# A change to a kernel

A Trainium2 kernel in Tile. Each change is traced through the code before it is run; then its result is given, and at the end why.

## The inputs

From the reference program:

~~~python
D_MODEL = 1024
BATCH = 1
SEQ = 2048
DEPTH = 1
ATTN_HEADS = 8
KV_HEADS = 2
Q_PER_KV = ATTN_HEADS // KV_HEADS
HEAD_DIM = 64
D_ATTN = ATTN_HEADS * HEAD_DIM
D_KV = KV_HEADS * HEAD_DIM
WINDOW = 128
BLOCK = 128
NUM_BUCKETS = 32
MAX_DISTANCE = 128
D_SSM = 512
SSM_GROUP = 16
N_SSM_GROUPS = D_SSM // SSM_GROUP
SSM_STATE = 64
N_DIRS = 2
N_BRANCHES = 2
EPS = 1e-6
NEG_INF = -1e30
D_IN = D_ATTN + 2 * D_KV + D_ATTN + 2 * D_SSM + N_BRANCHES * D_MODEL
SPLITS = (D_ATTN,
          D_ATTN + D_KV,
          D_ATTN + 2 * D_KV,
          2 * D_ATTN + 2 * D_KV,
          2 * D_ATTN + 2 * D_KV + D_SSM,
          2 * D_ATTN + 2 * D_KV + 2 * D_SSM)
kernel_name = "hybrid_gated_swa_s5_block"
_drawn_inputs = setup_inputs
def setup_inputs(seed: int = 0) -> dict:
    key = jax.random.key(seed)
    ks = jax.random.split(key, 24)
    nrm = lambda k, shape, scale: jax.random.normal(k, shape, jnp.float32) * scale
    L, G, P, C = DEPTH, N_SSM_GROUPS, SSM_STATE, SSM_GROUP
    a_im_init = math.pi * jnp.arange(P, dtype=jnp.float32)
    return {
        "x": nrm(ks[0], (BATCH, SEQ, D_MODEL), 1.0),
        "norm_gain": 1.0 + nrm(ks[1], (L, D_MODEL), 0.02),
        "w_in": nrm(ks[2], (L, D_MODEL, D_IN), D_MODEL ** -0.5),
        "b_gate": nrm(ks[3], (L, N_BRANCHES * D_MODEL), 0.02),
        "attn_sink": nrm(ks[4], (L, ATTN_HEADS), 0.5),
        "rel_bias_table": nrm(ks[5], (NUM_BUCKETS, ATTN_HEADS), 0.5),
        "ssm_a_re": -0.5 + nrm(ks[6], (L, N_DIRS, G, P), 0.01),
        "ssm_a_im": a_im_init + nrm(ks[7], (L, N_DIRS, G, P), 0.01),
        "ssm_log_dt": jax.random.uniform(ks[8], (L, N_DIRS, G), jnp.float32,
                                         math.log(1e-3), math.log(1e-1)),
        "ssm_b_re": nrm(ks[9], (L, N_DIRS, G, P, C), (2 * C) ** -0.5),
        "ssm_b_im": nrm(ks[10], (L, N_DIRS, G, P, C), (2 * C) ** -0.5),
        "ssm_c_re": nrm(ks[11], (L, N_DIRS, G, C, P), (2 * P) ** -0.5),
        "ssm_c_im": nrm(ks[12], (L, N_DIRS, G, C, P), (2 * P) ** -0.5),
        "ssm_d": nrm(ks[13], (L, D_SSM), 1.0),
        "w_glu": nrm(ks[14], (L, D_SSM, D_SSM), D_SSM ** -0.5),
        "b_glu": nrm(ks[15], (L, D_SSM), 0.02),
        "w_branch_attn": nrm(ks[16], (L, D_ATTN, D_MODEL), D_ATTN ** -0.5),
        "w_branch_ssm": nrm(ks[17], (L, D_SSM, D_MODEL), D_SSM ** -0.5),
        "w_out": nrm(ks[18], (L, D_MODEL, D_MODEL), D_MODEL ** -0.5),
        "final_norm_gain": 1.0 + nrm(ks[19], (D_MODEL,), 0.02),
    }
def setup_inputs(seed=0):
    import zlib
    import numpy as np
    out = dict(_drawn_inputs(seed))
    spreads = {}
    factors = {'norm_gain': 8.0,
     'b_gate': 21.74,
     'attn_sink': 8.0,
     'rel_bias_table': 3.25,
     'ssm_a_re': 64.0,
     'ssm_a_im': 46.2,
     'ssm_log_dt': 46.528,
     'ssm_b_re': 64.0,
     'ssm_b_im': 64.0,
     'ssm_c_re': 64.0,
     'ssm_c_im': 63.936,
     'b_glu': 40.097,
     'final_norm_gain': 8.044}
    for name, (base, spread) in spreads.items():
        noise = np.random.default_rng([zlib.crc32(name.encode()), seed]).standard_normal(out[name].shape)
        drawn = base * np.exp(spread * noise) if base else spread * noise
        out[name] = __import__('jax').numpy.asarray(drawn.astype(out[name].dtype))
    for name, factor in factors.items():
        out[name] = (out[name] * factor).astype(out[name].dtype)
    return out
~~~

## The kernel

This version passes the check below. Parts that the changes do not touch are left out, as marked.

~~~python
from contextlib import ExitStack
import concourse.bass as bass
import concourse.tile as tile
from concourse import mybir
from concourse._compat import with_exitstack
F32 = mybir.dt.float32
F32R = mybir.dt.float32r
I32 = mybir.dt.int32
BF16 = mybir.dt.bfloat16
AF = mybir.ActivationFunctionType
ALU = mybir.AluOpType
AX = mybir.AxisListType
PSUM = bass.MemoryType.PSUM
DRAM = bass.MemoryType.DRAM
S = 2048
D = 1024
KD = 8
BLK = 512
NBLK = 4
COL_Q, COL_K, COL_V, COL_ZA, COL_U, COL_ZS, COL_G = 0, 512, 640, 768, 1280, 1792, 2304
G, P, C, T = 32, 64, 16, 8
M = S // T
GB = 4
# ... lines 24 to 26 left out
WLAG = 2
WOP = 1
GELU_Q = 0.044715 ** 0.5
SCAN_SLOT = 0.994
FIRST = 1.711
LAG = 3
@with_exitstack
def kernel_body(
    ctx: ExitStack,
    tc: tile.TileContext,
    x, norm_gain, w_in, b_gate, attn_sink, rel_bias_table, ssm_a_re, ssm_a_im,
    ssm_log_dt, ssm_b_re, ssm_b_im, ssm_c_re, ssm_c_im, ssm_d, w_glu, b_glu,
    w_branch_attn, w_branch_ssm, w_out, final_norm_gain,
    c_ident, c_bucket, c_mask, c_eye,
    out,
    dbg=None,
):
    nc = tc.nc
    V, A, Q, PE = nc.vector, nc.scalar, nc.gpsimd, nc.tensor
# ... lines 46 to 48 left out
    dram = ctx.enter_context(tc.tile_pool(name="dram", bufs=1, space=DRAM))
    def scratch(name, shape):
        if dbg and name in dbg:
            return dbg[name]
        return dram.tile(shape, F32, name=name)
    uS = scratch("uS", [512, T, M])
    yS = scratch("yS", [512, T, M])
    qS = scratch("qS", [512, S])
    kS = scratch("kS", [128, S])
    vS = scratch("vS", [S, 128])
    zaS = scratch("zaS", [512, S])
    zsS = scratch("zsS", [512, S])
    gS = scratch("gS", [2048, S])
    aS = scratch("aS", [512, S])
    sS = scratch("sS", [512, S])
    bS = scratch("bS", [8, 512])
    zS = scratch("zS", [G // GB, 128, 15 * C])
    hS = scratch("hS", [2, 128, KD, BLK])
    const = ctx.enter_context(tc.tile_pool(name="const", bufs=1))
    wp = ctx.enter_context(tc.tile_pool(name="wp", bufs=1))
    h_pool = ctx.enter_context(ExitStack())
    stg = h_pool.enter_context(tc.tile_pool(name="stg", bufs=4))
    ps = ctx.enter_context(tc.tile_pool(name="ps", bufs=1, space=PSUM))
    PSB = {"pj": 3, "s1": 2, "s2": 2, "s3": 1}
    def bank(tag):
        return ps.tile([128, 512], F32, tag=tag, name=tag, bufs=PSB[tag])
    stores = []
    def store(dst, src):
        stores.append((1, dst, src))
    def flush(all_=False):
        keep = []
        for n, d, s in stores:
            if n <= 0 or all_:
                A.dma_start(out=d, in_=s)
            else:
                keep.append((n - 1, d, s))
        stores[:] = keep
    HALF = "half"
    sides = []
    laters = []
    def later(n, f):
        laters.append((n, f))
    def tick():
        flush()
        due = [f for n, f in laters if n <= 1]
        laters[:] = [(n - 1, f) for n, f in laters if n > 1]
        for f in due:
            f()
        turn()
    def turn():
        for sd in sides:
            if sd["done"]:
                continue
            sd["credit"] += 0.5 * sd["rate"]
            while sd["credit"] > 0.0:
                try:
                    sd["credit"] -= 0.5 if next(sd["gen"]) is HALF else 1.0
                except StopIteration:
                    sd["done"] = True
                    break
    def add_side(gen, rate=1.0):
        sd = {"gen": gen, "rate": rate, "credit": 0.0, "done": False}
        sides.append(sd)
        return sd
    def tick_side(sd):
        next(sd["gen"], None)
    def drain(sd):
        while not sd["done"]:
            tick()
    wraw = {}
    def load_w(key, src, kt, cols, tag="raw", bufs=2):
        r = wp.tile([128, KD, 128], F32, tag=tag, name="raw", bufs=bufs)
        v = r.rearrange("p k c -> p (k c)")[:, 0:kt * cols].rearrange("p (k c) -> p k c", k=kt)
        nc.sync.dma_start(out=v, in_=src.rearrange("(k p) c -> p k c", p=128))
        wraw[key] = v
    def split_w(key, kt, cols, tag="w", bufs=3, eng=Q):
        r = wraw.pop(key)
        res = []
        for nm in ("h", "l"):
            t = wp.tile([128, KD, 128], F32R, tag=tag + nm, name=tag + nm, bufs=bufs)
            res.append(t.rearrange("p k c -> p (k c)")[:, 0:kt * cols].rearrange("p (k c) -> p k c", k=kt))
        A.activation(res[0], r, AF.Copy)
        eng.tensor_tensor(res[1], r, res[0].bitcast(F32), ALU.subtract)
        return res
    witems = []
    wsplit = []
    wpos = {"load": 0, "split": 0, "lag": WLAG}
    def wload_to(i):
        while wpos["load"] <= min(i, len(witems) - 1):
            r = wp.tile([128, KD, 128], F32, tag="raw", name="raw", bufs=2)
            it = witems[wpos["load"]]
            k0 = 0
            if it[0] == "h":
                nc.sync.dma_start(out=r.rearrange("p k c -> p (k c)").rearrange("p (k c) -> p k c", k=2),
                                  in_=hS[it[1], :, it[2]:it[2] + 2])
            elif it[0] == "wo":
                wo_load(0, it[1], r.rearrange("p k c -> p (k c)").rearrange("p (k c) -> p k c", k=2))
            for src in it[:0 if it[0] in ("wo", "h") else len(it)]:
                kt = src.shape[0] // 128
                nc.sync.dma_start(out=r[:, k0:k0 + kt], in_=src.rearrange("(k p) c -> p k c", p=128))
                k0 += kt
            wraw[wpos["load"]] = r
            wpos["load"] += 1
    def wsplit_next():
        j = wpos["split"]
        wload_to(j)
        it = witems[j]
        if it[0] == "h":
            h_split(it[1], it[2], wraw.pop(j).rearrange("p k c -> p (k c)").rearrange("p (k c) -> p k c", k=2))
        elif it[0] == "wo":
            wo_split(0, it[1], wraw.pop(j).rearrange("p k c -> p (k c)").rearrange("p (k c) -> p k c", k=2), V)
        else:
            wsplit.append(split_w(j, KD, 128, eng=V if j == wpos["glu"] else Q))
        wpos["split"] += 1
        if wpos["lag"]:
            later(wpos["lag"], lambda: wload_to(j + 2))
        else:
            wload_to(j + 2)
    def wnext(ahead=1):
        wahead(1 + ahead)
        return wsplit.pop(0)
    def wahead(n):
        while len(wsplit) < n and wpos["split"] < len(witems):
            wsplit_next()
    def wpre():
        wload_to(1)
        wsplit_next()
    def mm3(pt, w, r, kt, start=True, stop=True):
        for k in range(kt):
            PE.matmul(pt, w[0][:, k], r[0][:, k], start=start and k == 0, stop=False)
            PE.matmul(pt, w[0][:, k], r[1][:, k], start=False, stop=False)
            PE.matmul(pt, w[1][:, k], r[0][:, k], start=False, stop=stop and k == kt - 1)
            if k == 3 and kt == KD:
                tick()
            elif k % 4 == 1:
                turn()
    ident = const.tile([128, 128], F32, name="ident")
    A.dma_start(out=ident, in_=c_ident)
    mhalf = const.tile([128, 4], F32, name="mhalf")
    V.memset(mhalf, -0.5)
    ngain = const.tile([128, KD], F32, name="ngain")
    A.dma_start(out=ngain, in_=norm_gain[0].rearrange("(k p) -> p k", p=128))
    hp = h_pool.enter_context(tc.tile_pool(name="hp", bufs=2))
    hblk = {}
    xt = {}
    def load_x(pool, b, tiles=range(4)):
        for i in tiles:
            t = pool.tile([128, D], F32, tag="x", name="x", bufs=8)
            nc.sync.dma_start(out=t, in_=x[b * BLK + i * 128:b * BLK + (i + 1) * 128, :])
            xt[b, i] = t
    def square(pool, b, i, ss):
        junk = pool.tile([128, D], BF16, tag="junk", name="junk", bufs=1)
        A.activation(junk, xt[b, i], AF.Square, accum_out=ss[:, i:i + 1])
    def stat(ss, rs, sl):
        V.tensor_scalar(rs[:, sl], ss[:, sl], 1.0 / D, 1e-6, ALU.mult, ALU.add)
        Q.tensor_tensor(rs[:, sl], rs[:, sl], mhalf[:, sl], ALU.pow)
    def make_h(pool, b):
        ss = pool.tile([128, 4], F32, tag="ss", name="ss", bufs=2)
        rs = pool.tile([128, 4], F32, tag="rs", name="rs", bufs=2)
# ... lines 208 to 216 left out
        hh = hp.tile([128, KD, BLK], F32R, tag="hh", name="hh")
        hl = hp.tile([128, KD, BLK], F32R, tag="hl", name="hl")
# ... lines 219 to 226 left out
        for i in range(4):
            xt.pop((b, i))
    bg2 = const.tile([128, 16], F32, name="bg2")
    def load_bg2():
        A.dma_start(out=bg2, in_=b_gate[0].rearrange("(k p) -> p k", p=128))
        Q.tensor_scalar(bg2, bg2, 0.5, 1.0, ALU.mult, ALU.mult)
    def proj(kind, e, b, w):
        pt = bank("pj")
        mm3(pt, w, hblk[b], KD)
        evac(kind, e, b, pt)
    def start(pool, keys, wsplit, wt):
        ss = pool.tile([128, 4], F32, tag="ss", name="ss", bufs=2)
        rs = pool.tile([128, 4], F32, tag="rs", name="rs", bufs=2)
        def sq(i):
            square(pool, 0, i, ss)
            stat(ss, rs, slice(i, i + 1))
        def scale(i):
            V.tensor_scalar_mul(xt[0, i], xt[0, i], rs[:, i:i + 1])
        sq(0)
        sq(1)
        scale(0)
        wsplit(keys[0])
        scale(1)
        hh = hp.tile([128, KD, BLK], F32R, tag="hh", name="hh")
        hl = hp.tile([128, KD, BLK], F32R, tag="hl", name="hl")
        hblk[0] = (hh, hl)
        pts = [bank("pj") for _ in keys]
        HB = BLK // 2
        def hk(k, c):
            pt = bank(("s1", "s2")[k % 2])[:, 0:HB]
            for i in range(2):
                PE.transpose(pt[:, i * 128:(i + 1) * 128], xt[0, c * 2 + i][:, k * 128:(k + 1) * 128], ident)
            cs = slice(c * HB, (c + 1) * HB)
            A.activation(hh[:, k, cs], pt, AF.Copy, scale=ngain[:, k:k + 1])
            V.scalar_tensor_tensor(hl[:, k, cs], pt, ngain[:, k:k + 1], hh[:, k, cs].bitcast(F32), ALU.mult, ALU.subtract)
        def mm(i, c, k, wi, hi):
            cs = slice(c * HB, (c + 1) * HB)
            PE.matmul(
                pts[i][:, cs], wt[keys[i]][wi][:, k], hblk[0][hi][:, k, cs], start=k == 0 and wi == 0 and hi == 0,
                stop=k == KD - 1 and wi == 1,
            )
        for j in range(KD + LAG):
            if j < KD:
                hk(j, 0)
            if j == 2:
                sq(2)
            elif j == 5:
                sq(3)
                scale(2)
            elif j == 7:
                scale(3)
            if j >= LAG:
# ... lines 279 to 304 left out
        for i in range(4):
            xt.pop((0, i))
    def evac(kind, e, b, pt):
        tok = slice(b * BLK, (b + 1) * BLK)
        st = stg.tile([128, BLK], F32, tag="st", name="st")
        row = slice(e * 128, (e + 1) * 128)
        if kind == "u":
            sv = st.rearrange("p (j m) -> p j m", j=T)
            A.activation(sv, pt.rearrange("p (m j) -> p j m", j=T)[:, ::-1], AF.Copy)
            store(uS[row, :, b * 64:(b + 1) * 64], sv)
        elif kind == "k":
            A.activation(st, pt, AF.Copy)
            store(kS[:, tok], st)
        elif kind == "v":
            A.activation(st, pt, AF.Copy)
            def flip():
                p2 = bank("s2")
                for i in range(4):
                    PE.transpose(p2[:, i * 128:(i + 1) * 128], st[:, i * 128:(i + 1) * 128], ident)
                s2 = stg.tile([128, BLK], F32, tag="st", name="st")
                A.activation(s2, p2, AF.Copy)
                store(vS[tok, :].rearrange("(a p) c -> p a c", p=128), s2.rearrange("p (a c) -> p a c", a=4))
            later(2, flip)
        elif kind == "q":
            A.activation(st, pt, AF.Copy, scale=0.125)
            store(qS[row, tok], st)
        elif kind in ("za", "zs"):
            th = stg.tile([128, BLK], F32, tag="th", name="th", bufs=2)
            A.activation(th, pt, AF.Tanh, scale=0.5)
            V.scalar_tensor_tensor(st, th, 1.0, pt, ALU.add, ALU.mult)
            store((zaS if kind == "za" else zsS)[row, tok], st)
        else:
            A.activation(st, pt, AF.Tanh, scale=0.5, bias=bg2[:, e:e + 1])
            store(gS[row, tok], st)
        tick()
    BASE = {"q": COL_Q, "k": COL_K, "v": COL_V, "za": COL_ZA, "u": COL_U, "zs": COL_ZS, "g": COL_G}
    def wcols(kind, e):
        c0 = BASE[kind] + e * 128
        return w_in[:, c0:c0 + 128]
    prm_pool = ctx.enter_context(ExitStack())
    prm = prm_pool.enter_context(tc.tile_pool(name="prm", bufs=1))
    wi_re = prm.tile([128, G, T], F32, name="wi_re")
    wi_im = prm.tile([128, G, T], F32, name="wi_im")
    wo_re = prm.tile([128, G, T], F32, name="wo_re")
    wo_im = prm.tile([128, G, T], F32, name="wo_im")
    NLEV = 8
    lv_re = prm.tile([128, G, NLEV], F32, name="lv_re")
    lv_im = prm.tile([128, G, NLEV], F32, name="lv_im")
    lv_ni = prm.tile([128, G, NLEV], F32, name="lv_ni")
    lv_sw = prm.tile([128, G, 2, NLEV], F32, name="lv_sw")
    bx_re = prm.tile([128, G + 1, C], F32, name="bx_re")
    bx_im = prm.tile([128, G + 1, C], F32, name="bx_im")
    bb_re, bb_im = bx_re[:, 0:G], bx_im[:, 0:G]
    cc_re = prm.tile([128, G, C], F32, name="cc_re")
    cc_im = prm.tile([128, G, C], F32, name="cc_im")
    dd = prm.tile([128, G // GB], F32, name="dd")
    eye = prm.tile([128, C], F32, name="eye")
    def ssm_params(pool):
        n_ = [0]
        def sm(shape=(128, G), dt=F32):
            n_[0] += 1
            return pool.tile(list(shape), dt, name=f"sm{n_[0]}")
        raw = sm((32, 3, 128))
        pw_re, pw_im = sm((128, G, T + 1)), sm((128, G, T + 1))
        for i, src in ((0, ssm_a_re), (1, ssm_a_im)):
            nc.sync.dma_start(out=raw[:, i].rearrange("g (d p) -> g d p", d=2), in_=src[0].rearrange("d g p -> g d p"))
        dt2 = sm((32, 2))
        nc.sync.dma_start(out=dt2, in_=ssm_log_dt[0].rearrange("d g -> g d"))
        for d in range(2):
            V.tensor_copy(raw[:, 2, d * 64:(d + 1) * 64], dt2[:, d:d + 1].to_broadcast([32, 64]))
        for src, dst in ((ssm_b_re, bb_re), (ssm_b_im, bb_im)):
# ... lines 376 to 378 left out
        for i, src in enumerate((ssm_c_re, ssm_c_im)):
# ... lines 380 to 405 left out
        def tt(o, a, b, op):
            V.tensor_tensor(o, a, b, op)
            return o
        def ts(o, a, s1, s2, o1, o2):
            if s2 is None:
                V.tensor_scalar(o, a, s1, None, o1)
            else:
                V.tensor_scalar(o, a, s1, s2, o1, o2)
            return o
        def stt(o, a, s, b, o1, o2):
            V.scalar_tensor_tensor(o, a, s, b, o1, o2)
            return o
        MAGIC = 12582912.0
        def rnd(a, mul):
            o = ts(sm(), a, mul, MAGIC, ALU.mult, ALU.add)
            return ts(o, o, MAGIC, None, ALU.subtract, None)
        def horner(z, cs):
            o = ts(sm(), z, cs[0], cs[1], ALU.mult, ALU.add)
            for c_ in cs[2:]:
                tt(o, o, z, ALU.mult)
                ts(o, o, c_, None, ALU.add, None)
            return o
# ... lines 428 to 493 left out
        def cmul(or_, oi_, a, b):
            tt(t1, a[0], b[0], ALU.mult)
            tt(t2, a[1], b[1], ALU.mult)
            t3 = n3
            t4 = n4
            tt(t3, a[0], b[1], ALU.mult)
            tt(t4, a[1], b[0], ALU.mult)
            tt(or_, t1, t2, ALU.subtract)
            tt(oi_, t3, t4, ALU.add)
# ... lines 503 to 516 left out
        for dst_i, dst_o, src in ((wi_re, wo_re, pw_re), (wi_im, wo_im, pw_im)):
# ... lines 518 to 522 left out
        tb = [pool.tile([128, G, C], F32, tag=f"tb{i}", name=f"tb{i}") for i in range(4)]
# ... lines 524 to 532 left out
    def ssm(pool):
# ... lines 534 to 536 left out
        NB = G // GB
        sh = [128, GB, T, C]
        def bc(t, i, wide):
            return t[:, i * GB:(i + 1) * GB].unsqueeze(3 if wide else 2).to_broadcast(sh)
        def table(i, tag, p_re, p_im, q_re, q_im, bufs):
            tmp = [pool.tile(sh, F32, tag=f"t{n}", name=f"t{n}") for n in range(2)]
            o = [pool.tile(sh, F32, tag=f"{tag}{n}", name=f"{tag}{n}", bufs=bufs) for n in range(2)]
            pr, pi, qr, qi = bc(p_re, i, 1), bc(p_im, i, 1), bc(q_re, i, 0), bc(q_im, i, 0)
            for n, (a, b, c, d, op) in enumerate(((pr, qr, pi, qi, ALU.subtract), (pr, qi, pi, qr, ALU.add))):
                Q.tensor_tensor(tmp[0], a, b, ALU.mult)
                Q.tensor_tensor(tmp[1], c, d, ALU.mult)
                Q.tensor_tensor(o[n], tmp[0], tmp[1], op)
            return o
        def prep_w(i):
            st[i] = {"wt": table(i, "wt", wi_re, wi_im, bb_re, bb_im, 1)}
        def prep_o(i):
            st[i]["wo"] = table(i, "wo", wo_re, wo_im, cc_re, cc_im, 1)
        def split_o(i):
            st[i]["ws"] = [split(t, sh, f"ws{n}", 1) for n, t in enumerate(st[i].pop("wo"))]
        def sign_o(i):
            wo = st[i]["wo"]
            A.activation(wo[1], wo[1], AF.Copy, scale=-1.0)
            ncc = pool.tile([128, GB, C], F32, tag="ncc", name="ncc", bufs=2)
            A.activation(ncc, cc_im[:, i * GB:(i + 1) * GB], AF.Copy, scale=-1.0)
            st[i]["ncc"] = ncc
        def chan(t, g):
            return bass.AP(tensor=t.tensor, offset=t.offset + g * C * T * M, ap=[[M, T], [T * M, C], [1, M]])
        def load_u(i):
            U = pool.tile([128, GB, M], F32, tag="u", name="u")
            for g in range(GB):
                nc.sync.dma_start(out=U[:, g], in_=chan(uS, i * GB + g))
            raw_u[i] = U
        def split(raw, shape, tag, bufs):
            hi, lo = [pool.tile(shape, F32R, tag=tag + t, name=tag + t, bufs=bufs) for t in "hl"]
            A.activation(hi, raw, AF.Copy)
            V.tensor_tensor(lo, raw, hi.bitcast(F32), ALU.subtract)
            return hi, lo
        def split_u(i, half):
            u = raw_u[i][:, half * 2:half * 2 + 2]
            st[i].setdefault("U", []).append(split(u, [128, 2, M], f"U{half}", 2))
            if half == 1 and i + 1 < NB:
                load_u(i + 1)
        def split_m(i):
            st[i]["M"] = split(st[i].pop("m"), [128, GB, 128], "M", 1)
        def mats(i):
# ... lines 582 to 584 left out
            W = s["W"] = [pool.tile([128, 2, GB, 128], F32R, tag=t, name=t) for t in ("Wh", "Wl")]
            def low(n, pt):
                wh, wl = (t[:, n].rearrange("p g c -> p (g c)") for t in W)
                V.tensor_tensor(wl, pt, wh.bitcast(F32), ALU.subtract)
# ... lines 589 to 599 left out
        def zmat(i):
# ... lines 601 to 605 left out
            Z = pool.tile([128, 15 * C], F32, tag="Z", name="Z")
            pf, pb = bank("s2"), bank("s2")
            def two(t, g):
                return t[:, g0 + g:g0 + g + 2].rearrange("p g c -> p (g c)")
# ... lines 610 to 625 left out
            Mt = pool.tile([128, GB, 128], F32, tag="M", name="M")
# ... lines 627 to 635 left out
        def inject(i):
            s = st[i]
            X = pool.tile([128, GB, 2, M + 2], F32, tag="X", name="X", bufs=2)
# ... lines 639 to 648 left out
        def scan(i):
            g0 = i * GB
            X = st[i]["X"]
            def fma(dst, src, lev, n):
# ... lines 653 to 663 left out
                else:
                    sh = [128, GB, 2, n]
                    t = pool.tile([128, GB, 2, 32], F32, tag="ft", name="ft", bufs=1)[:, :, :, 0:n]
                    u = pool.tile([128, GB, 2, 32], F32, tag="fu", name="fu", bufs=1)[:, :, :, 0:n]
# ... lines 668 to 683 left out
        def hcopy(i, half):
            X = st[i]["X"]
            gs = slice(half * 2, half * 2 + 2)
            st[i]["H"] = H = [pool.tile([128, 2, 2, M], F32R, tag=t, name=t) for t in ("Hh", "Hl")]
            for rows, xv in ((f, X[f, gs, :, 0:M]), (b_, X[b_, gs, :, M - 1::-1])):
                A.activation(H[0][rows], xv, AF.Copy)
            for rows, xv in ((f, X[f, gs, :, 0:M]), (b_, X[b_, gs, :, M - 1::-1])):
                V.tensor_tensor(H[1][rows], xv, H[0][rows].bitcast(F32), ALU.subtract)
        def emit(i, half):
            s = st[i]
            H = s["H"]
# ... lines 695 to 706 left out
            Y = stg.tile([128, BLK], F32, tag="st", name="Y")
# ... lines 708 to 771 left out
    def bias_vectors(pool):
        bv = pool.tile([8, 512], F32, tag="tb0", name="bv")
        oh = pool.tile([32, 512], F32, tag="tb1", name="oh")
        tab = pool.tile([32, 8], F32, name="tab")
        mk = pool.tile([8, 512], F32, tag="tb2", name="mk")
# ... lines 777 to 779 left out
        def mm():
            pt = bank("s2")
            PE.matmul(pt[0:8], tab, oh, start=True, stop=True)
            V.tensor_tensor(bv, pt[0:8], mk, ALU.add)
        later(8, mm)
        later(10, lambda: A.dma_start(out=bS, in_=bv))
    def attention(pool, order):
        bias = pool.tile([128, 8, 384], F32, name="bias", tag="bias", bufs=1)
        nsk = pool.tile([128, 8], F32, tag="nsk", name="nsk", bufs=1)
        sk = pool.tile([128, 8], F32, tag="sk", name="sk", bufs=1)
# ... lines 790 to 792 left out
        kst = pool.tile([128, 2, 2, S], F32R, tag="kst", name="kst", bufs=1)
        vst = pool.tile([128, S // 128, 2, 128], F32R, tag="vst", name="vst", bufs=1)
        kv = {}
        def kv_load(n):
            tok = slice(n * 512, (n + 1) * 512)
            r = pool.tile([128, 4, 384], F32, tag="p", name="kvr", bufs=2).rearrange("p h c -> p (h c)")
            kr = r[:, 0:1024].rearrange("p (h t) -> p h t", h=2)
            vr = r[:, 1024:1536].rearrange("p (a h c) -> p a h c", a=4, h=2)
            A.dma_start(out=kr[0:64], in_=kS[:, tok].rearrange("(h p) t -> p h t", p=64))
            A.dma_start(out=vr, in_=vS[tok].rearrange("(a p) (h c) -> p a h c", p=128, h=2))
            kv[n] = (kr, vr)
# ... lines 804 to 807 left out
        for n in range(3, -1, -1):
            tok = slice(n * 512, (n + 1) * 512)
            kr, vr = kv.pop(n)
            ka, kb = kst[:, 0, :, tok], kst[:, 1, :, tok]
            vh = vst[:, n * 4:(n + 1) * 4, :, 0:64]
# ... lines 813 to 825 left out
        def load(u):
            n, kv = u
            qr = pool.tile([64, 4, 128], F32, tag="qr", name="qr", bufs=2)
            A.dma_start(
                out=qr, in_=qS[kv * 256:(kv + 1) * 256, n * 128:(n + 1) * 128].rearrange("(h p) t -> p h t", p=64)
            )
            st[u] = dict(qr=qr)
        def loadz(u):
            n, kv = u
            za = pool.tile([128, 2, 128], F32, tag="za", name="za", bufs=2)
            A.dma_start(
                out=za, in_=zaS[kv * 256:(kv + 1) * 256, n * 128:(n + 1) * 128].rearrange("(h p) t -> p h t", p=128)
            )
            st[u]["za"] = za
        def qsplit(u):
            s = st[u]
            qs = pool.tile([128, 4, 128], F32R, tag="qs", name="qs", bufs=2)
            A.activation(qs[0:64], s["qr"], AF.Copy)
            V.tensor_tensor(qs[64:128], s["qr"], qs[0:64].bitcast(F32), ALU.subtract)
            s["qs"] = qs
            n, kv = u
            k0, k1 = max(n - 1, 0), min(n + 2, S // 128)
            s["k"] = (k0, k1)
            s["w"] = (k1 - k0) * 128
            s["p"] = pool.tile([128, 4, 384], F32, tag="p", name="p", bufs=2)
            s["sml"] = pool.tile([128, 8, 4], F32, tag="sml", name="sml", bufs=3)
        def scores(u, h):
# ... lines 853 to 856 left out
            r0 = 383 - (k0 - n + 1) * 128
            r1 = r0 - w if r0 >= w else None
            mx = s["sml"][:, 0]
            pt = bank("s1")
# ... lines 861 to 866 left out
        def soft(u, half):
# ... lines 868 to 871 left out
            hh = slice(kv * 4 + half * 2, kv * 4 + half * 2 + 2)
            mx, nm, es, den = (s["sml"][:, i, hs] for i in range(4))
            V.scalar_tensor_tensor(nm, mx, -1.0, nsk[:, hh], ALU.mult, ALU.min)
            V.tensor_tensor(es, sk[:, hh], nm, ALU.add)
            for j in range(2):
                h = half * 2 + j
                A.activation(p[:, h, 0:w], p[:, h, 0:w], AF.Exp, bias=nm[:, j:j + 1], accum_out=den[:, j:j + 1])
            A.activation(es, es, AF.Exp)
        def norm(u, half):
            s = st[u]
            w, p = s["w"], s["p"]
            hs = slice(half * 2, half * 2 + 2)
            mx, nm, es, den, rec = (s["sml"][:, i, hs] for i in range(5))
            V.tensor_tensor(den, den, es, ALU.add)
            V.reciprocal(rec, den)
            for j in range(2):
                h = half * 2 + j
                V.tensor_scalar_mul(p[:, h, 0:w], p[:, h, 0:w], rec[:, j:j + 1])
        def trans(u, i):
            s = st[u]
            if i >= s["k"][1] - s["k"][0]:
                return
            pt = bank("s2")
            for h in range(4):
                PE.transpose(pt[:, h * 128:(h + 1) * 128], s["p"][:, h, i * 128:(i + 1) * 128], ident)
            ph = pool.tile([128, 512], F32R, tag="ph", name="ph", bufs=3)
            pl = pool.tile([128, 512], F32R, tag="pl", name="pl", bufs=3)
            A.activation(ph, pt, AF.Copy)
            s[i] = (ph, pl)
            return lambda: V.tensor_tensor(pl, pt, ph.bitcast(F32), ALU.subtract)
        def values(u, i):
            n, kv = u
            s = st[u]
            nk = s["k"][1] - s["k"][0]
            if i >= nk:
                return
            if i == 0:
                s["po"] = bank("s3")
            for r, t in enumerate(s[i]):
                PE.matmul(
                    s["po"], vst[:, s["k"][0] + i, kv], t, start=i == 0 and r == 0, stop=i == nk - 1 and r == 1
                )
        def gather(u):
            po = st[u]["po"]
            st[u]["up"] = up = pool.tile([64, 4, 128], F32, tag="up", name="up", bufs=1)
            A.activation(up, po[64:128].rearrange("p (h t) -> p h t", h=4), AF.Copy)
        def result(u):
            n, kv = u
            s = st.pop(u)
            po, up = s["po"], s["up"]
            ob = pool.tile([128, 2, 128], F32, tag="ob", name="ob", bufs=2)
            pv = po[0:64].rearrange("p (h t) -> p h t", h=4)
            for par in range(2):
                V.tensor_tensor(ob[par * 64:(par + 1) * 64], pv[:, par::2], up[:, par::2], ALU.add)
            V.scalar_tensor_tensor(ob, ob, 0.5, s["za"], ALU.mult, ALU.mult)
            late.append((aS[kv * 256:(kv + 1) * 256, n * 128:(n + 1) * 128].rearrange("(h p) t -> p h t", p=128), ob))
        def put():
            if late:
                d_, o_ = late.pop()
                A.dma_start(out=d_, in_=o_)
        while "q1" not in ready:
            yield
        NU = len(order)
        load(order[0])
        yield
        load(order[1])
        yield
        qsplit(order[0])
        yield
        def unit(i):
            return order[i] if 0 <= i < NU else None
        for i in range(NU + 3):
            u0, u1, u2 = unit(i), unit(i - 1), unit(i - 2)
            for m in range(6):
                end = None
                if u1 is not None and m in (2, 4, 5):
                    end = trans(u1, (2, 4, 5).index(m))
                if u0 is not None and m < 4:
                    scores(u0, m)
                if m == 5 and u1 is not None:
                    values(u1, 0)
                if m < 2 and u2 is not None:
                    values(u2, 1 + m)
                if m == 0 and u1 is not None:
                    norm(u1, 1)
                if m == 1:
                    nx = unit(i + 1)
                    if nx is not None:
                        qsplit(nx)
                if m == 2:
                    if u2 is not None:
                        gather(u2)
                    if u0 is not None:
                        soft(u0, 0)
                if m == 3:
                    put()
                    if u2 is not None:
                        result(u2)
                    if u1 is not None:
                        loadz(u1)
                if m == 4 and u0 is not None:
                    soft(u0, 1)
                if m == 5:
                    if u0 is not None:
                        norm(u0, 0)
                    nx = unit(i + 2)
                    if nx is not None:
                        if nx[0] < 8:
                            while "q0" not in ready:
                                yield
                        load(nx)
                if end is not None:
                    end()
                yield HALF
    with tc.manual_schedule():
# ... lines 987 to 989 left out
        BO = (2, 3, 1, 0)
        wo = {}
        def wo_load(n, k, r):
            nc.sync.dma_start(
                out=r, in_=w_out[0, k * 128:(k + 2) * 128, n * BLK:(n + 1) * BLK].rearrange("(k p) c -> p k c", p=128)
            )
        def h_split(b, k, r):
            if k == 0:
                hblk[b] = [hp.tile([128, KD, BLK], F32R, tag=t, name=t) for t in ("hh", "hl")]
            hh, hl = hblk[b]
            ks = slice(k, k + 2)
            A.activation(hh[:, ks], r, AF.Copy)
            Q.tensor_tensor(hl[:, ks], r, hh[:, ks].bitcast(F32), ALU.subtract)
        def wo_split(n, k, r, eng):
            if (0, n) not in wo:
                wo[0, n] = hp.tile([128, KD, BLK], F32R, tag="hh", name="woh")
                wo[1, n] = hp.tile([128, KD, BLK], F32R, tag="hl", name="wol")
            ks = slice(k, k + r.shape[1])
            A.activation(wo[0, n][:, ks], r, AF.Copy)
            eng.tensor_tensor(wo[1, n][:, ks], r, wo[0, n][:, ks].bitcast(F32), ALU.subtract)
        first, shared, second = rest + gates[:13], gates[13:], rest + gates[:13]
        for key in first + shared:
            witems.append([wcols(*key)])
        for b in range(2):
            for k in range(0, KD, 2):
                witems.append(("h", b, k))
        for key in second:
            witems.append([wcols(*key)])
        wpos["glu"] = len(witems) + 2
        for b in BO:
            for e in (0, 2):
                if b == BO[0]:
                    witems.append(("wo", e))
                    witems.append(("wo", e + 4))
                witems.append([w_glu[0, :, (e + i) * 128:(e + i + 1) * 128] for i in range(2)])
            for e in range(KD):
                witems.append([w[0, :, e * 128:(e + 1) * 128] for w in (w_branch_attn, w_branch_ssm)])
        xp = s1.enter_context(tc.tile_pool(name="xp", bufs=1))
        wI = s1.enter_context(tc.tile_pool(name="wI", bufs=1))
        s2 = ExitStack()
        hx = s2.enter_context(tc.tile_pool(name="hx", bufs=1))
        wlist = [("u", 0), ("u", 1), ("u", 2), ("u", 3), ("k", 0), ("v", 0)]
        wt = {}
        def wsplit1(key):
            if len(wt) < 3:
                wt[key] = split_w(key, KD, 128)
                return
            r = wraw.pop(key)
            th = wI.tile([128, KD, 128], F32R, name=f"wh{key[0]}{key[1]}")
            tl = wI.tile([128, KD, 128], F32R, name=f"wl{key[0]}{key[1]}")
            A.activation(th, r, AF.Copy)
            Q.tensor_tensor(tl, r, th.bitcast(F32), ALU.subtract)
            wt[key] = (th, tl)
        def spill(b, k):
            ks = slice(k, k + 2)
            t = hx.tile([128, 2, BLK], F32, tag="hx", name="hx", bufs=2)
            Q.tensor_tensor(t, hblk[b][0][:, ks].bitcast(F32), hblk[b][1][:, ks].bitcast(F32), ALU.add)
            store(hS[b, :, ks], t)
        load_x(xp, 0, (0, 1))
        load_w(wlist[0], wcols(*wlist[0]), KD, 128)
        load_x(xp, 0, (2, 3))
        load_w(wlist[1], wcols(*wlist[1]), KD, 128)
        for b in range(NBLK):
            gen = None
            for i, key in enumerate(wlist):
                if b == 0 and 0 < i <= 3:
                    wsplit1(wlist[i + 2])
                    if i + 3 < len(wlist):
                        load_w(wlist[i + 3], wcols(*wlist[i + 3]), KD, 128)
                if i == 1 and b + 1 < NBLK:
                    gen = add_side(make_h(xp, b + 1), RATE1)
                    if b + 2 < NBLK:
                        load_x(xp, b + 2)
                if b == 2 and i == 3:
                    s2.close()
                    spool = s1.enter_context(tc.tile_pool(name="spool", bufs=1))
# ... lines 1066 to 1074 left out
                if b == 0 and i == 0:
                    sg = start(xp, wlist[0:2], wsplit1, wt)
                    next(sg)
                    wsplit1(wlist[1])
                    load_w(wlist[2], wcols(*wlist[2]), KD, 128)
                    load_x(xp, 1)
                    next(sg)
                    wsplit1(wlist[2])
                    load_w(wlist[3], wcols(*wlist[3]), KD, 128)
                    next(sg, None)
                elif b > 0 or i > 1:
                    proj(key[0], key[1], b, wt[key])
                if b < 2 and 1 < i:
                    spill(b, 2 * (i - 2))
            if gen is not None:
                drain(gen)
        drain(pr)
        flush(True)
        s1.close()
        order = [(n, kv) for n in list(range(8, 16)) + list(range(7, -1, -1)) for kv in range(2)]
        ready = set()
        def chain():
            with tc.tile_pool(name="sp", bufs=1) as sp:
                yield from ssm(sp)
            prm_pool.close()
            with tc.tile_pool(name="ap", bufs=1) as ap:
                yield from attention(ap, order)
            open_final()
            yield from gelu_prep(BO[0], 0)
            yield from attn_prep(BO[0], 0)
            load_zs(BO[0], 0)
            load_zs(BO[0], 1)
        GC = 0.7978845608028654
        fin = {}
        def open_final():
            fp = fin["fp"] = ctx.enter_context(tc.tile_pool(name="fp", bufs=1))
            bgl = fin["bgl"] = fp.tile([128, 4], F32, name="bgl")
            A.dma_start(out=bgl, in_=b_glu[0].rearrange("(k p) -> p k", p=128))
            V.tensor_scalar(bgl, bgl, 0.5, None, ALU.mult)
            fg = fin["fg"] = fp.tile([128, D], F32, name="fg")
            A.dma_start(out=fg, in_=final_norm_gain.partition_broadcast(128))
        def ftile(shape, dt, tag, name, bufs=1):
            return fin["fp"].tile(shape, dt, tag=tag, name=name, bufs=bufs)
        def gtile(name):
            return stg.tile([128, BLK], F32, tag="st", name=name)
        def ttile(name):
            return stg.tile([128, BLK], F32, tag="th", name=name, bufs=2)
        gx, ax, sx, mx = {}, {}, {}, {}
        def gelu_prep(b, lag):
# ... lines 1124 to 1126 left out
            def ld(e):
                t = ftile([128, D], F32, "xr", "yt", 3)
                y = t[:, 0:BLK].rearrange("p (j m) -> p j m", j=T)
                A.dma_start(out=y, in_=yS[e * 128:(e + 1) * 128, :, b * 64:(b + 1) * 64])
                ta = t[:, BLK:D]
                tl[e] = (y.rearrange("p j m -> p m j"), ta, ta.rearrange("p (m j) -> p m j", j=T))
            def g0(e):
                yv, ta, tav = tl[e]
                A.activation(tav, yv, AF.Square, scale=GELU_Q)
            def g1(e):
                yv, ta, tav = tl[e]
                V.scalar_tensor_tensor(tav, tav, 1.0, yv, ALU.add, ALU.mult)
            def g2(e):
                yv, ta, tav = tl[e]
                A.activation(ta, ta, AF.Tanh, scale=GC)
            def g3(e):
                yv, ta, tav = tl[e]
                V.scalar_tensor_tensor(tav, tav, 1.0, yv, ALU.add, ALU.mult)
                A.activation(gh[:, e], ta, AF.Copy)
            def g4(e):
                yv, ta, tav = tl.pop(e)
                V.tensor_tensor(gl[:, e], ta, gh[:, e].bitcast(F32), ALU.subtract)
            def g12(e):
                g1(e)
                g2(e)
# ... lines 1152 to 1164 left out
        def attn_prep(b, lag):
# ... lines 1166 to 1169 left out
            def ld(e):
                ar[e] = gtile("ar")
                A.dma_start(out=ar[e], in_=aS[e * 128:(e + 1) * 128, tok])
# ... lines 1173 to 1176 left out
            for e in range(4):
                if lag:
                    yield
                r = ar.pop(e)
                A.activation(ah[:, e], r, AF.Copy)
                V.tensor_tensor(al[:, e], r, ah[:, e].bitcast(F32), ALU.subtract)
# ... lines 1183 to 1186 left out
        def load_zs(b, e):
            zst[b, e] = gtile("zs")
            A.dma_start(out=zst[b, e], in_=zsS[e * 128:(e + 1) * 128, b * BLK:(b + 1) * BLK])
        def load_gt(b, e):
            gts[b, e] = []
            for n in range(2):
                gt = gtile("gt")
                A.dma_start(out=gt, in_=gS[n * D + e * 128:n * D + (e + 1) * 128, b * BLK:(b + 1) * BLK])
                gts[b, e].append(gt)
        def glu(b):
            gh, gl = gx.pop(b)
            sx[b] = [ftile([128, 4, BLK], F32R, t, t) for t in ("sh", "sl")]
            sh, sl = sx[b]
            for e in range(4):
# ... lines 1201 to 1207 left out
                ta = ttile("ta")
                zs = zst.pop((b, e))
                g2 = ftile([128, BLK], F32, "g2", "g2")
                V.tensor_tensor(g2, gh[:, e].bitcast(F32), gl[:, e].bitcast(F32), ALU.add)
# ... lines 1212 to 1221 left out
        def branch(b, nxt):
            mx[b] = [[ftile([128, BLK], F32R, f"{t}{e}", t) for e in range(KD)] for t in ("mh", "ml")]
            mh, ml = mx[b]
            acts = (ax.pop(b), sx.pop(b))
            load_gt(b, 1)
            ws = {}
# ... lines 1228 to 1245 left out
                    def low(e=e, r=m):
                        V.scalar_tensor_tensor(ml[e], r, 0.5, mh[e].bitcast(F32), ALU.mult, ALU.subtract)
# ... lines 1248 to 1262 left out
        def load_xr(b, t, q=None):
            r0 = b * BLK + t * 128
            xrs[b, t] = ftile([128, D], F32, "xr", "xr", 3)
            (q or nc.sync).dma_start(out=xrs[b, t], in_=x[r0:r0 + 128, :])
# ... lines 1267 to 1311 left out
            def f1():
                jk = ttile("jk").bitcast(BF16)
                A.activation(jk, xr, AF.Square, accum_out=sm[:, 0:1])
            def f2():
                V.tensor_scalar(sm[:, 1:2], sm[:, 0:1], 1.0 / D, 1e-6, ALU.mult, ALU.add)
                Q.tensor_tensor(sm[:, 1:2], sm[:, 1:2], mhalf[:, 0:1], ALU.pow)
            def f3():
                V.scalar_tensor_tensor(xr, xr, sm[:, 1:2], fin["fg"], ALU.mult, ALU.mult)
            def f4():
                A.dma_start(out=out[r0:r0 + 128, :], in_=xr)
# ... lines 1322 to 1326 left out
        for key in first:
# ... lines 1328 to 1342 left out
        for key in second[:-3]:
# ... lines 1344 to 1375 left out
_INS = ['x', 'norm_gain', 'w_in', 'b_gate', 'attn_sink', 'rel_bias_table', 'ssm_a_re', 'ssm_a_im',
        'ssm_log_dt', 'ssm_b_re', 'ssm_b_im', 'ssm_c_re', 'ssm_c_im', 'ssm_d', 'w_glu', 'b_glu',
        'w_branch_attn', 'w_branch_ssm', 'w_out', 'final_norm_gain']
_OUTS = [((1, 2048, 1024), 'float32')]
def _consts():
# ... lines 1381 to 1392 left out
    return [("c_ident", ident), ("c_bucket", bucket), ("c_mask", mask), ("c_eye", _np.tile(ident[:16, :16], (8, 1)))]
def kernel(**inputs):
# ... lines 1395 to 1401 left out
    for name, a in [(n, _np.ascontiguousarray(inputs[n])) for n in _INS] + _consts():
        arrays[f"in_{name}_dram"] = a
        args.append(nc.dram_tensor(f"in_{name}_dram", a.shape, _mybir.dt.from_np(a.dtype), kind="ExternalInput").ap())
    for i, (shape, dtype) in enumerate(_OUTS):
        dt = _mybir.dt.from_np(_np.dtype(dtype))
        args.append(nc.dram_tensor(f"out_{i}_dram", shape, dt, kind="ExternalOutput").ap())
# ... lines 1408 to 1413 left out
~~~

## The check

Each version is built for the chip and then run in the instruction-level simulator with its race detector on. The run must end, and the outputs must be finite and agree with the reference within bounds. A version can fail by a data race, a semaphore race, a deadlock, NaN or inf, wrong values, a read of memory that it has not written, or a refusal by the build. The simulator fills memory that was never written with NaN and refuses most reads of bytes that still belong to an earlier tile. Tile gives a tile its slot at its first write; tiles of one tag take their slots in the order in which the code first writes them, while other ready work may be reordered; a deadlock over slots is found when the kernel is built.

## Change 1, to the kernel above

~~~diff
--- before.py
+++ after.py
@@ -64,6 +64,7 @@
     bS = scratch("bS", [8, 512])
     zS = scratch("zS", [G // GB, 128, 15 * C])
     hS = scratch("hS", [2, 128, KD, BLK])
+    cS = scratch("cS", [35, 2, 128, KD * 128])
     const = ctx.enter_context(tc.tile_pool(name="const", bufs=1))
     wp = ctx.enter_context(tc.tile_pool(name="wp", bufs=1))
     h_pool = ctx.enter_context(ExitStack())
@@ -133,17 +134,33 @@
     witems = []
     wsplit = []
     wpos = {"load": 0, "split": 0, "lag": WLAG}
+    saved = {}
+    def save(n, res):
+        saved[n] = True
+        for i, t in enumerate(res):
+            stores.append((2 + 2 * i, cS[n, i], t.rearrange("p k c -> p (k c)").bitcast(F32)))
+    def reload(n):
+        assert saved[n]
+        res = []
+        for i, nm in enumerate(("wh", "wl")):
+            t = wp.tile([128, KD, 128], F32R, tag=nm, name=nm, bufs=3)
+            nc.sync.dma_start(out=t.rearrange("p k c -> p (k c)").bitcast(F32), in_=cS[n, i])
+            res.append(t)
+        return res
     def wload_to(i):
         while wpos["load"] <= min(i, len(witems) - 1):
+            it = witems[wpos["load"]]
+            if it[0] == "c":
+                wpos["load"] += 1
+                continue
             r = wp.tile([128, KD, 128], F32, tag="raw", name="raw", bufs=2)
-            it = witems[wpos["load"]]
             k0 = 0
             if it[0] == "h":
                 nc.sync.dma_start(out=r.rearrange("p k c -> p (k c)").rearrange("p (k c) -> p k c", k=2),
                                   in_=hS[it[1], :, it[2]:it[2] + 2])
             elif it[0] == "wo":
                 wo_load(0, it[1], r.rearrange("p k c -> p (k c)").rearrange("p (k c) -> p k c", k=2))
-            for src in it[:0 if it[0] in ("wo", "h") else len(it)]:
+            for src in it[0] if it[0] not in ("wo", "h") else ():
                 kt = src.shape[0] // 128
                 nc.sync.dma_start(out=r[:, k0:k0 + kt], in_=src.rearrange("(k p) c -> p k c", p=128))
                 k0 += kt
@@ -157,8 +174,12 @@
             h_split(it[1], it[2], wraw.pop(j).rearrange("p k c -> p (k c)").rearrange("p (k c) -> p k c", k=2))
         elif it[0] == "wo":
             wo_split(0, it[1], wraw.pop(j).rearrange("p k c -> p (k c)").rearrange("p (k c) -> p k c", k=2), V)
+        elif it[0] == "c":
+            wsplit.append(reload(it[1]))
         else:
             wsplit.append(split_w(j, KD, 128, eng=V if j == wpos["glu"] else Q))
+            if it[1] is not None:
+                save(it[1], wsplit[-1])
         wpos["split"] += 1
         if wpos["lag"]:
             later(wpos["lag"], lambda: wload_to(j + 2))
@@ -1008,22 +1029,31 @@
             A.activation(wo[0, n][:, ks], r, AF.Copy)
             eng.tensor_tensor(wo[1, n][:, ks], r, wo[0, n][:, ks].bitcast(F32), ALU.subtract)
         first, shared, second = rest + gates[:13], gates[13:], rest + gates[:13]
+        slot = {key: n for n, key in enumerate(second)}
         for key in first + shared:
-            witems.append([wcols(*key)])
+            witems.append(([wcols(*key)], slot.get(key)))
         for b in range(2):
             for k in range(0, KD, 2):
                 witems.append(("h", b, k))
         for key in second:
-            witems.append([wcols(*key)])
+            witems.append(("c", slot[key]))
         wpos["glu"] = len(witems) + 2
         for b in BO:
             for e in (0, 2):
                 if b == BO[0]:
                     witems.append(("wo", e))
                     witems.append(("wo", e + 4))
-                witems.append([w_glu[0, :, (e + i) * 128:(e + i + 1) * 128] for i in range(2)])
+                n = len(slot) + e // 2
+                if b == BO[0]:
+                    witems.append(([w_glu[0, :, (e + i) * 128:(e + i + 1) * 128] for i in range(2)], n))
+                else:
+                    witems.append(("c", n))
             for e in range(KD):
-                witems.append([w[0, :, e * 128:(e + 1) * 128] for w in (w_branch_attn, w_branch_ssm)])
+                n = len(slot) + 2 + e
+                if b == BO[0]:
+                    witems.append(([w[0, :, e * 128:(e + 1) * 128] for w in (w_branch_attn, w_branch_ssm)], n))
+                else:
+                    witems.append(("c", n))
         xp = s1.enter_context(tc.tile_pool(name="xp", bufs=1))
         wI = s1.enter_context(tc.tile_pool(name="wI", bufs=1))
         s2 = ExitStack()
~~~

### Trace

1. Hunks in order.
 - `cS = scratch("cS", [35, 2, 128, KD * 128])`: a DRAM tile, 35 slots of high and low halves.
 - `save` queues two stores from a split weight. `reload` takes tags `wh`/`wl` (bufs=3) and fills them by DMA on `nc.sync`.
 - `wload_to` skips "c" items before a `raw` tile is made and iterates `it[0]`.
 - `wsplit_next` gains a "c" arm and calls `save` after the split.
 - `witems` entries become `(list, n)` or `("c", n)`. `slot` maps each key of `second` to its index.

2. Item format. For `([wcols(*key)], n)`, `it[0]` is a list, so `it[0] == "h"`, `"wo"` and `"c"` are all False. `for src in it[0] if it[0] not in ("wo", "h") else ()` parses as a conditional iterable and gives one source for w_in (kt=8) and two for glu or branch (kt=4 each; k0 goes 0, 4, 8). The "h" items keep `it[1], it[2]`, and the "wo" items keep `it[1]`. Both still reach their old arms. In the "h" arm nothing is appended and `it[1]` is not taken as a slot, because the `save` test sits inside the `else`.

3. Does 35 hold every index? `rest` is in a left-out line. By the column bases the remaining kinds are q, za and zs, 512 columns each, thus 12 keys. `gates` has 2048/128 = 16. Then `second` has 12 + 13 = 25 keys, glu uses 25 and 26 (`e // 2` for e = 0, 2), and branch uses 27 to 34. The highest index is 34 and the count is 35, so the constant agrees.

4. Is every reloaded slot saved? `first` equals `second` by construction, so each of the 25 keys gets an integer. `gates[13:]` gives None and is not saved. Slot 0 passes `it[1] is not None`, which a truth test would have lost. For BO[0]=2 the glu and branch items save 25 to 34; for b = 3, 1, 0 they reload them. `wpos["glu"] = len(witems) + 2` is evaluated before the two "wo" items are added, so it still names the first glu item, whose low half goes to V.

5. `raw` slots, bufs=2. At split j the tile j is popped and read, then `wload_to(j + 2)` makes tile j+2 while j+1 is live: two tiles. With "c" items the load position advances without a tile, so the live count only falls. Last trip: `min(i, len(witems) - 1)` still bounds the loop. For the first "h" item after `shared`, `wload_to(j)` at the head of the split covers a late load. `continue` follows the increment, so the loop ends.

6. Store contents. `t.rearrange("p k c -> p (k c)").bitcast(F32)` is [128, 1024] fp32, and `cS[n, i]` is [128, 1024] fp32. The Trainium skill's DMA page says a float32r destination always counts as a cast and a cast is SWDGE only. Both sides here are F32: `A.dma_start` on a bitcast source and `nc.sync.dma_start` on a bitcast destination. No cast arises, and neither operand is in PSUM. The bytes saved were already written as F32R by `A.activation` and the subtract, so reloading restores identical bits. Could the build object to a matmul reading an F32R tile whose writer is a DMA under F32? No printed line or page states such a rule; it stays a residual doubt.

7. Is the store emitted before its tile is replaced? `flush` issues at `n <= 0`. With 2, the ticks give 1, 0, issue: the third tick. With 4, the low half goes at the fifth. `wh`/`wl` have three slots, so item j's slots are rewritten at split j+3. In the w_in phase `proj` has a tick in `mm3` (k == 3, kt == KD) and one at the end of `evac`: two per projection. With one projection per item that is six ticks over three items, already beyond five; more blocks per item give more. `wahead` splitting two items at the start does not alter this much: the fourth split needs two pops first. The loop bodies are left out, so the exact number cannot be formed, but two blocks per weight (b = 2, 3 before the h items) gives four ticks per item and eight over two.

8. The same question for glu and branch. There kt is 4, so `mm3` calls only `turn()`, and ticks come from lines left out. Each glu item serves two e values; each branch item serves two products (attn and ssm). One tick for each product gives two per item, six over three items, against the five needed. One tick per item would be too few: the low store would then name a tile whose slot a later `split_w` wants, a slot cycle. The deciding lines are left out, so this is an open risk rather than a finding.

9. Is DRAM order kept? `cS` is a DRAM pool tile, so accesses to `cS[n, i]` are tracked, and a reload must wait for the completion of the store, not its issue. This meets the skill's warning that two DMAs are not ordered by queue, provided that the store is emitted first. Slot 24, the last in `first`, is followed by 3 shared and 8 "h" items before "c" 0, and by 24 more before its own reload. Slot 34 is saved as the last branch item of b=2; its reload comes after 2 glu and 7 branch reloads of b=3. Even one tick per item gives more than five. Slot 25 has the same ten-item distance.

10. Can queues wait on each other in a circle? `reload` on SP waits for the matmuls of item j-3 and for its store on A. Those matmuls precede in code order, since at most the current and the ahead items are held. The A store waits for the Q subtract of the same item, emitted at least three ticks earlier. The later `raw` loads on SP stand behind `reload`, which itself needs only earlier work. No cycle appears on the printed lines.

11. Reader form. `mm3` reads `w[0][:, k]`; `reload` returns two [128, KD, 128] tiles, the same shape and dtype as the `split_w` views with kt = 8, cols = 128. Tags "wh"/"wl" equal `tag + nm`, so the slots are shared and SBUF does not grow. DRAM grows by 35 × 1 MiB, small against HBM.

12. Weighing. The riskiest new access is the delayed store of the low half from a three-slot tile; `stores.append((2 + 2 * i, ...))` with two ticks per projection closes it in the w_in phase, while branch and glu depend on unseen tick calls. The second doubt is the F32-view DMA into an F32R tile; the bitcasts on both sides keep it free of a cast. No certain fault was met, so the forecast is a pass, with a slot deadlock as the main alternative.

Verdict before the run: it passes the check (chance of passing: 73 in 100).

### Result

The version passed the check. It also gave the right result on a Trainium2 chip.

## Why change 1 passed

A near version deadlocked:

~~~text
DeadlockException: Deadlock detected!
Tile wh_11031 (needed by I-11032, InstDMACopy from kernel.py::150) is waiting for a slot of tag 'wh' (without tag= or offset=, a tile's tag is its name) of pool 'wp' (bufs=3); all of that tag's slots are held by wh_10905, wh_10952, wh_11004.
Tile s2_11217 (needed by I-11218, InstMatmult from kernel.py::1308) is waiting for a slot of tag 's2' (without tag= or offset=, a tile's tag is its name) of pool 'ps' (bufs=2); all of that tag's slots are held by s2_11148, s2_11181.
If the tiles on a line above must be live at the same time, raise bufs= for their tag or give some of them another tag.
  line 1437, in kernel: with _tile.TileContext(nc) as tc:
~~~

From that version to this one:

~~~diff
--- before.py
+++ after.py
@@ -140,15 +140,16 @@
         for i, t in enumerate(res):
             stores.append((2 + 2 * i, cS[n, i], t.rearrange("p k c -> p (k c)").bitcast(F32)))
+    def reload(n):
+        assert saved[n]
+        res = []
+        for i, nm in enumerate(("wh", "wl")):
+            t = wp.tile([128, KD, 128], F32R, tag=nm, name=nm, bufs=3)
+            nc.sync.dma_start(out=t.rearrange("p k c -> p (k c)").bitcast(F32), in_=cS[n, i])
+            res.append(t)
+        return res
     def wload_to(i):
         while wpos["load"] <= min(i, len(witems) - 1):
             it = witems[wpos["load"]]
             if it[0] == "c":
-                assert it[1] in saved
-                res = []
-                for n, nm in enumerate(("wh", "wl")):
-                    t = wp.tile([128, KD, 128], F32R, tag=nm, name=nm, bufs=3)
-                    nc.sync.dma_start(out=t.rearrange("p k c -> p (k c)").bitcast(F32), in_=cS[it[1], n])
-                    res.append(t)
-                wraw[wpos["load"]] = res
                 wpos["load"] += 1
                 continue
@@ -175,5 +176,5 @@
             wo_split(0, it[1], wraw.pop(j).rearrange("p k c -> p (k c)").rearrange("p (k c) -> p k c", k=2), V)
         elif it[0] == "c":
-            wsplit.append(wraw.pop(j))
+            wsplit.append(reload(it[1]))
         else:
             wsplit.append(split_w(j, KD, 128, eng=V if j == wpos["glu"] else Q))
~~~

The place most easily broken is when a "c" item takes its `wh`/`wl` tiles. Both tags have `bufs=3`, and Tile gives a slot at the first write, here the DMA. The passing code writes only in `wsplit.append(reload(it[1]))`, called from `wsplit_next`. On the path through `wnext`, `wahead` bounds that by `while len(wsplit) < n`. With `wnext(ahead=1)` the split in use and the waiting ones fit three slots, so the next reload needs a tile whose matmuls were already written.

The near version made the tiles in `wload_to`, which `wsplit_next` drives to `j + 2`. That distance suits `raw`, but here items j+1 and j+2 claim `wh` while item j and the one before it still hold theirs: four tiles for three slots. The message shows it: `InstDMACopy` for wh_11031 waits while wh_10905, wh_10952 and wh_11004 hold every slot. A matmul waiting for an `s2` bank completes the stall; likely the last uses of a held weight stand behind it, but the message does not name those pairs. The slot rule comes from the code's `bufs=3` and the message. The load loop now only advances past "c".

Contents and order hold too: `slot` is built from `second`, every slot is saved before its reload, and both DMA sides are viewed as F32, so no cast arises.

The trace in hindsight. The forecast was right. Step 10 decided it: at most the current and ahead items are held, so reload waits only for earlier work. It never named the early claim through `wload_to(j + 2)`, and step 12 ranked the delayed low-half store first instead.

Step 10 is false in "The A store waits for the Q subtract": the high half waits only for `A.activation`, and for the item at `wpos["glu"]` the low half comes from V. Step 9 is false in "Slot 25 has the same ten-item distance": the two "wo" items before the second glu item of b=2 make it twelve entries of `witems`, which only adds margin. The other counts recompute: 25 + 2 + 8 = 35 slots, third and fifth tick, nine items between saving slot 34 and reloading it.

Steps 3, 7 and 8 rested on left-out lines. The pass settles the tick doubt of step 8 and, with the chip run, the F32-view doubt of step 6.

To carry over. When a cached, ready-made weight replaces a load-then-split path, check at which call its DMA first writes the tile: a prefetch distance that suits the raw tag may claim more slots of the split tag than its `bufs` while earlier weights are still to be read.
